# A change to a kernel

A Trainium2 kernel in Tile for eight cores. Each change is traced through the code before it is run; then its result is given, and at the end why.

## The inputs

From the reference program:

~~~python
D_MODEL = 1024
BATCH = 1
SEQ = 2048
DEPTH = 2
CHUNK = 64
HEAD_DIM = 64
ROPE_THETA = 10000.0
EPS = 1e-6
NEG_INF = -1e30
A_Q_HEADS = 8
A_KV_HEADS = 2
A_WINDOW = 128
A_WIN_CHUNKS = A_WINDOW // CHUNK
B_HEADS = 8
B_PREV_CHUNKS = 8
B_MAX_REL = 128
C_HEADS = 8
C_V_DIM = 2 * HEAD_DIM
Q_BLOCK = 128
A_Q = A_Q_HEADS * HEAD_DIM
A_KV = A_KV_HEADS * HEAD_DIM
A_W = A_Q
B_W = B_HEADS * HEAD_DIM
EVEN_IN = A_Q + 2 * A_KV + A_W + 4 * B_W
EVEN_MIX = A_W + B_W
C_QK = C_HEADS * 2 * HEAD_DIM
C_W = C_HEADS * C_V_DIM
ODD_IN = 2 * C_QK + 2 * C_W
N_EVEN = (DEPTH + 1) // 2
N_ODD = DEPTH // 2
EVEN_SIZES = (A_Q, A_KV, A_KV, A_W, B_W, B_W, B_W, B_W)
kernel_name = "chunk_causal_hybrid_swa_relbias_diffattn"
_drawn_inputs = setup_float32
def setup_float32(seed: int = 0) -> dict:
    key = jax.random.key(0)
    ks = jax.random.split(key, 24)
    f32 = jnp.float32
    def gain(k, shape):
        return jnp.ones(shape, f32) + 0.02 * jax.random.normal(k, shape, f32)
    return {
        "x": jax.random.normal(ks[0], (BATCH, SEQ, D_MODEL), f32),
        "ev_norm": gain(ks[1], (N_EVEN, D_MODEL)),
        "ev_w_in": jax.random.normal(ks[2], (N_EVEN, D_MODEL, EVEN_IN), f32) * D_MODEL ** -0.5,
        "ev_w_out": jax.random.normal(ks[3], (N_EVEN, EVEN_MIX, D_MODEL), f32) * EVEN_MIX ** -0.5,
        "ev_a_q_norm": gain(ks[4], (N_EVEN, HEAD_DIM)),
        "ev_a_k_norm": gain(ks[5], (N_EVEN, HEAD_DIM)),
        "ev_a_sinks": jax.random.normal(ks[6], (N_EVEN, A_Q_HEADS), f32),
        "ev_b_q_norm": gain(ks[7], (N_EVEN, HEAD_DIM)),
        "ev_b_k_norm": gain(ks[8], (N_EVEN, HEAD_DIM)),
        "ev_b_rel_bias": 0.5 * jax.random.normal(ks[9], (N_EVEN, B_HEADS, 2 * B_MAX_REL + 1), f32),
        "od_norm": gain(ks[10], (N_ODD, D_MODEL)),
        "od_w_in": jax.random.normal(ks[11], (N_ODD, D_MODEL, ODD_IN), f32) * D_MODEL ** -0.5,
        "od_w_out": jax.random.normal(ks[12], (N_ODD, C_W, D_MODEL), f32) * C_W ** -0.5,
        "od_q_norm": gain(ks[13], (N_ODD, HEAD_DIM)),
        "od_k_norm": gain(ks[14], (N_ODD, HEAD_DIM)),
        "od_lambda_q1": 0.1 * jax.random.normal(ks[15], (N_ODD, HEAD_DIM), f32),
        "od_lambda_k1": 0.1 * jax.random.normal(ks[16], (N_ODD, HEAD_DIM), f32),
        "od_lambda_q2": 0.1 * jax.random.normal(ks[17], (N_ODD, HEAD_DIM), f32),
        "od_lambda_k2": 0.1 * jax.random.normal(ks[18], (N_ODD, HEAD_DIM), f32),
        "od_subln": gain(ks[19], (N_ODD, C_V_DIM)),
    }
def setup_float32(seed=0):
    import zlib
    import numpy as np
    out = dict(_drawn_inputs(seed))
    spreads = {}
    factors = {'ev_norm': 8.0,
     'ev_a_q_norm': 8.0,
     'ev_a_k_norm': 8.0,
     'ev_a_sinks': 8.0,
     'ev_b_q_norm': 8.0,
     'ev_b_k_norm': 8.0,
     'ev_b_rel_bias': 2.875,
     'od_norm': 3.695,
     'od_q_norm': 7.012,
     'od_k_norm': 7.223,
     'od_lambda_q1': 2.692,
     'od_lambda_k1': 3.707,
     'od_lambda_q2': 2.876,
     'od_lambda_k2': 5.849,
     'od_subln': 8.0}
    for name, (base, spread) in spreads.items():
        noise = np.random.default_rng([zlib.crc32(name.encode()), seed]).standard_normal(out[name].shape)
        drawn = base * np.exp(spread * noise) if base else spread * noise
        out[name] = __import__('jax').numpy.asarray(drawn.astype(out[name].dtype))
    for name, factor in factors.items():
        out[name] = (out[name] * factor).astype(out[name].dtype)
    return out
def setup_inputs():
    return {k: jnp.asarray(v).astype(jnp.bfloat16) for k, v in setup_float32(0).items()}
~~~

## The kernel

This version passes the check below.

~~~python
import math
import numpy as np
import concourse.bass as bass
import concourse.tile as tile
from concourse import mybir
from concourse.masks import make_identity
F32 = mybir.dt.float32
F16 = mybir.dt.float16
BF16 = mybir.dt.bfloat16
ACT = mybir.ActivationFunctionType
ALU = mybir.AluOpType
AX = mybir.AxisListType
S, D, P, NT = 2048, 1024, 128, 16
EPS = 1e-6
BIG = 60000.0
GROUPS = [list(range(8))]
EVEN_OFF = dict(aq=0, ak=512, av=640, ag=768, bq=1280, bk=1792, bv=2304, bg=2816)
def input_shard_spec():
    eight = ("core_a", "core_b", "hbm")
    return {
        "ev_a_sinks": (None, eight),
        "ev_b_rel_bias": (None, eight, None),
    }
def _tables():
    inv = 1.0 / (10000.0 ** (np.arange(0, 64, 2, dtype=np.float32) / np.float32(64)))
    ang = np.arange(S, dtype=np.float32)[:, None] * inv[None, :].astype(np.float32)
    cos, sin = np.cos(ang).astype(np.float32), np.sin(ang).astype(np.float32)
    tok = lambda a: np.ascontiguousarray(a.reshape(NT, P, 32).transpose(1, 0, 2))
    ch = np.arange(S) // 64
    oh16 = (ch[None, :] % 16 == np.arange(16)[:, None]).astype(np.float32)
    oh32 = (ch[None, :] == np.arange(32)[:, None]).astype(np.float32)
    qa = np.zeros((16, S), np.float32)
    qb = np.zeros((32, S), np.float32)
    for t in range(NT):
        for cq in (2 * t, 2 * t + 1):
            cols = slice(cq * 64, cq * 64 + 64)
            okA = {(cq - j) % 16 for j in range(3)}
            okB = {(cq - j) % 16 for j in range(9)}
            for j in range(16):
                qa[j, cols] = 0.0 if j in okA else -BIG
                qb[j, cols] = 0.0 if j in okB else -BIG
            for c in range(2 * t - 8, 2 * t - 2):
                qb[16 + c % 16, cols] = 1.0
    qc = np.where(np.arange(32)[:, None] <= ch[None, :], 0.0, -BIG).astype(np.float32)
    auxA = np.stack([qa, oh16 * BIG], 1)
    auxB = np.stack([qb, np.concatenate([oh16 * BIG, oh16], 0)], 1)
    auxC = np.zeros((64, 2, S), np.float32)
    auxC[0, 1] = 1.0
    auxC[1:33] = np.stack([qc, oh32 * BIG], 1)
    return tok(cos), tok(sin), auxA.astype(np.float16), auxB.astype(np.float16), auxC.astype(np.float16)
def kernel(tc, ins, outs):
    nc = tc.nc
    out = outs[0]
    cos_np, sin_np, auxA_np, auxB_np, auxC_np = _tables()
    cos_d = nc.inline_tensor(cos_np, name="cos_tab")
    sin_d = nc.inline_tensor(sin_np, name="sin_tab")
    auxA_d = nc.inline_tensor(auxA_np, name="aux_a")
    auxB_d = nc.inline_tensor(auxB_np, name="aux_b")
    auxC_d = nc.inline_tensor(auxC_np, name="aux_c")
    lam_init = 0.8 - 0.6 * math.exp(-0.3)
    V, A, G, PE = nc.vector, nc.scalar, nc.gpsimd, nc.tensor
    pid = nc.partition_id()
    from contextlib import ExitStack
    with ExitStack() as es:
        es.enter_context(nc.allow_non_contiguous_dma(reason="small gathers"))
        es.enter_context(nc.allow_low_precision(reason="fp16 operands"))
        cst = es.enter_context(tc.tile_pool(name="cst", bufs=1))
        wk = es.enter_context(tc.tile_pool(name="wk", bufs=3))
        sm = es.enter_context(tc.tile_pool(name="sm", bufs=6))
        l1s = ExitStack()
        l1p = l1s.enter_context(tc.tile_pool(name="l1p", bufs=1))
        xo = cst.tile([P, 2, D], BF16, name="xo")
        mhalf = cst.tile([P, 4], F32, name="mhalf")
        V.memset(mhalf[:], -0.5)
        warm = cst.tile([P, 1], F32, name="warm")
        A.activation(warm[:], mhalf[:, 0:1], ACT.Exp)
        g1 = cst.tile([P, D], BF16, name="g1", tag="gd")
        nc.sync.dma_start(out=xo[:, 0, :], in_=ins["x"][0, bass.ds(pid * 128, 128), :])
        A.dma_start(out=g1[:], in_=ins["ev_norm"][0].partition_broadcast(P))
        nc.sync.dma_start(out=xo[:, 1, :], in_=ins["x"][0, bass.ds(pid * 128 + 1024, 128), :])
        def bload(ap1d, n, name, q=G):
            t = cst.tile([P, n], BF16, name=name)
            q.dma_start(out=t[:], in_=ap1d.partition_broadcast(P))
            return t
        gaq = bload(ins["ev_a_q_norm"][0], 64, "gaq")
        gak = bload(ins["ev_a_k_norm"][0], 64, "gak")
        gbq = bload(ins["ev_b_q_norm"][0], 64, "gbq")
        gbk = bload(ins["ev_b_k_norm"][0], 64, "gbk")
        gq2 = bload(ins["od_q_norm"][0], 64, "gq2")
        gk2 = bload(ins["od_k_norm"][0], 64, "gk2")
        cosT = cst.tile([P, NT, 32], F32, name="cosT", tag="yr0")
        sinT = cst.tile([P, NT, 32], F32, name="sinT", tag="yr1")
        nc.sync.dma_start(out=cosT[:], in_=cos_d[:])
        nc.sync.dma_start(out=sinT[:], in_=sin_d[:])
        w1 = cst.tile([P, 8, 512], BF16, name="w1")
        w1v = ins["ev_w_in"][0].rearrange("(k p) n -> p k n", p=P)
        kvh = (pid // 4) * 64
        hq = pid * 64
        secs = [("aq", hq), ("bq", hq), ("ak", kvh), ("bk", hq), ("av", kvh), ("bv", hq), ("ag", hq), ("bg", hq)]
        for j, (nm, off) in enumerate(secs):
            nc.sync.dma_start(out=w1[:, :, j * 64:(j + 1) * 64], in_=w1v[:, :, bass.ds(off + EVEN_OFF[nm], 64)])
        idb = cst.tile([P, P], BF16, name="idb")
        make_identity(nc, idb[:])
        idh = cst.tile([P, P], F16, name="idh")
        V.tensor_copy(idh[:], idb[:])
        QK2 = cst.tile([P, 2, 2, S], F16, name="QK2")
        hT = [cst.tile([P, 1024], F16, name=f"hT{h}") for h in range(2)]
        yT = [cst.tile([P, 8, 128], F16, name=f"yT{h}") for h in range(2)]
        x2 = cst.tile([P, 2, D], F32, name="x2")
        def rms_scale(dst, ssq, inv_n, eps, n):
            t = sm.tile([P, n], F32, name="rms_t", tag=f"rms{n}")
            V.tensor_scalar(t[:], ssq, inv_n, eps, ALU.mult, ALU.add)
            G.tensor_tensor(dst, t[:], mhalf[:, 0:n], ALU.pow)
        def a2a(src, dst):
            with tc.collective(replica_groups=GROUPS, shared_outs=[dst[:]], sems=1) as cc:
                (recv,) = cc.sems
                inc = cc.remote_dma_broadcast_einops(dst[:], src[:], remote_sem=recv, rearrange="R p S c -> S p R c")
                cc.wait_inc(recv, inc, acquire=[dst[:]])
        def gather(src, dst):
            with tc.collective(replica_groups=GROUPS, shared_outs=[dst[:]], sems=1) as cc:
                (recv,) = cc.sems
                inc = cc.remote_dma_broadcast_einops(dst[:], src[:], remote_sem=recv, repeat="R p f -> S p R f")
                cc.wait_inc(recv, inc, acquire=[dst[:]])
        ps_ = es.enter_context(tc.tile_pool(name="ps1", bufs=1, space=bass.MemoryType.PSUM))
        class PS:
            def tile(self, shape, dt, name=None, tag=None):
                tag = tag or name
                return ps_.tile(shape, dt, name=name, tag=tag, bufs={"pj": 2, "S": 2}.get(tag, 1))
        ps = PS()
        hn = {}
        def norm(src, gain, h):
            h16 = wk.tile([P, D], F16, name="h16", bufs=1)
            ss = sm.tile([P, 1], F32, name="ss2")
            A.activation(h16[:], src, ACT.Square, accum_out=ss[:])
            rs = sm.tile([P, 1], F32, name="rs2")
            rms_scale(rs[:], ss[:], 1.0 / D, EPS, 1)
            V.scalar_tensor_tensor(h16[:], src, rs[:], gain[:], ALU.mult, ALU.mult)
            hn[h] = h16
        def norm_a(src, h):
            h16 = wk.tile([P, D], F16, name="h16", bufs=1)
            ss = sm.tile([P, 1], F32, name="ss2")
            A.activation(h16[:], src, ACT.Square, accum_out=ss[:])
            rs = sm.tile([P, 1], F32, name="rs2")
            rms_scale(rs[:], ss[:], 1.0 / D, EPS, 1)
            hn[h] = (h16, rs)
        def norm_b(src, gain, h):
            h16, rs = hn[h]
            V.scalar_tensor_tensor(h16[:], src, rs[:], gain[:], ALU.mult, ALU.mult)
            hn[h] = h16
        def spread(h, dst):
            h16 = hn[h]
            th = ps.tile([P, 8, P], F16, name="thp", tag="pt")
            for k in range(8):
                PE.transpose(th[:, k, :], h16[:, k * P:(k + 1) * P], idh[:])
            A.copy(hT[h][:], th[:].rearrange("p k c -> p (k c)"))
            gather(hT[h], dst)
        hA1 = [cst.tile([P, 8, 1024], F16, name=f"hB{h}", tag=f"xh{h}") for h in range(2)]
        for h in range(2):
            norm(xo[:, h, :], g1, h)
            spread(h, hA1[h])
        QKa = l1p.tile([P, 2, S], F16, name="QKa")
        QKb = l1p.tile([P, 2, S], F16, name="QKb")
        V.memset(QKa[64:128], 0.0)
        V.memset(QKb[0:64], 0.0)
        nc.sync.dma_start(out=QKa[64:80], in_=auxA_d[:])
        nc.sync.dma_start(out=QKb[0:32], in_=auxB_d[:])
        rel = ins["ev_b_rel_bias"]
        T = nc.dram_tensor("rel_ext", [1, 384], BF16)
        r1 = rel[0, 0:1, :]
        nc.sync.dma_start(out=T[0:1, 0:256], in_=r1[:, 1:257])
        nc.sync.dma_start(out=T[0, 256:383].unsqueeze(1), in_=r1[0, 256:257].partition_broadcast(127))
        biasn = l1p.tile([P, 256], BF16, name="biasn")
        hk = wk.tile([P, 256], BF16, name="hk", tag="th", bufs=2)
        nc.sync.dma_start(out=hk[:], in_=bass.AP(T[:].tensor, 0, [[1, P], [1, 256]]))
        V.tensor_copy(biasn[:], hk[:, ::-1])
        cfb = cst.tile([P, 1], BF16, name="cfb")
        V.memset(cfb[:], 1.0)
        nc.sync.dma_start(out=cfb[16:32], in_=r1[0, 256:257].partition_broadcast(16))
        V.tensor_scalar(QKb[0:32, 0, :], QKb[0:32, 0, :], cfb[0:32], None, ALU.mult)
        sinkb = cst.tile([P, 1], BF16, name="sinkb")
        nc.sync.dma_start(out=sinkb[:], in_=ins["ev_a_sinks"][0].partition_broadcast(P))
        sink = cst.tile([P, 1], F32, name="sink")
        V.tensor_copy(sink[:], sinkb[:])
        nsk = cst.tile([P, 2], F32, name="nsk")
        V.memset(nsk[:], 3.0e38)
        V.tensor_scalar(nsk[:, 0:1], sinkb[:], -1.0, None, ALU.mult)
        def rope_tables(gq, gk, nm, pool):
            g = cst.tile([P, 2, 64], F32, name="gt" + nm)
            gn = cst.tile([P, 2, 64], F32, name="gn" + nm)
            V.tensor_scalar(g[:, 0, :], gq[:], 0.125, None, ALU.mult)
            V.tensor_copy(g[:, 1, :], gk[:])
            V.tensor_scalar(gn[:, :, 0:32], g[:, :, 32:64], -1.0, None, ALU.mult)
            V.tensor_copy(gn[:, :, 32:64], g[:, :, 0:32])
            c = pool.tile([P, NT, 2, 64], F32, name="C" + nm)
            s = pool.tile([P, NT, 2, 64], F32, name="Sn" + nm)
            for j in range(2):
                for tab, gg, dst in ((cosT, g, c), (sinT, gn, s)):
                    V.tensor_tensor(
                        dst[:, :, j, :].rearrange("p t (h d) -> p t h d", h=2),
                        tab[:].unsqueeze(2).to_broadcast([P, NT, 2, 32]),
                        gg[:, j, :].rearrange("p (h d) -> p h d", h=2).unsqueeze(1).to_broadcast([P, NT, 2, 32]),
                        ALU.mult)
            return c, s
        C1, S1 = rope_tables(gaq, gak, "1", l1p)
        gb = cst.tile([P, 2, 64], F32, name="gb")
        V.tensor_scalar(gb[:, 0, :], gbq[:], 0.125, None, ALU.mult)
        V.tensor_copy(gb[:, 1, :], gbk[:])
        w2 = cst.tile([P, 8, 512], BF16, name="w2")
        w2v = ins["od_w_in"][0].rearrange("(k p) n -> p k n", p=P)
        for j in range(4):
            nc.sync.dma_start(out=w2[:, :, j * 128:(j + 1) * 128], in_=w2v[:, :, bass.ds(pid * 128 + j * 1024, 128)])
        wo1 = cst.tile([P, 8, D], BF16, name="wo1", tag="wo")
        nc.sync.dma_start(out=wo1[0:64], in_=ins["ev_w_out"][0, 0:512, :].rearrange("(r p) n -> p r n", p=64))
        nc.sync.dma_start(out=wo1[64:128], in_=ins["ev_w_out"][0, 512:1024, :].rearrange("(r p) n -> p r n", p=64))
        g2 = cst.tile([P, D], BF16, name="g2", tag="gd")
        nc.sync.dma_start(out=g2[:], in_=ins["od_norm"][0].partition_broadcast(P))
        sub = bload(ins["od_subln"][0], 128, "sub", nc.sync)
        for m in range(2):
            nc.sync.dma_start(out=QK2[0:64, m], in_=auxC_d[:])
        subs = cst.tile([P, 128], F32, name="subs")
        V.tensor_scalar(subs[:], sub[:], 0.5 * (1.0 - lam_init), None, ALU.mult)
        lqs = [bload(ins["od_lambda_" + n][0], 64, "l" + n, nc.sync) for n in ("q1", "k1", "q2", "k2")]
        lsum = cst.tile([P, 2], F32, name="lsum")
        ltmp = cst.tile([P, 64], F32, name="ltmp")
        for j in range(2):
            V.tensor_tensor(ltmp[:], lqs[2 * j][:], lqs[2 * j + 1][:], ALU.mult)
            V.tensor_reduce(lsum[:, j:j + 1], ltmp[:], AX.X, ALU.add)
        lexp = cst.tile([P, 2], F32, name="lexp")
        A.activation(lexp[:], lsum[:], ACT.Exp)
        nlam = cst.tile([P, 1], F32, name="nlam")
        V.tensor_tensor(nlam[:], lexp[:, 1:2], lexp[:, 0:1], ALU.subtract)
        V.tensor_scalar(nlam[:], nlam[:], -lam_init, None, ALU.add)
        yr = [cst.tile([P, 8, 128], F16, name=f"yr{h}", tag=f"yr{h}") for h in range(2)]
        V1 = l1p.tile([P, NT, 128], F16, name="V1")
        V2 = cst.tile([P, NT, 130], F16, name="V2")
        V.memset(V2[:, :, 128:130], 1.0)
        SG = cst.tile([P, NT, 128], F16, name="SG")
        hA = [cst.tile([P, 8, 1024], F16, name=f"hA{h}", tag=f"xh{h}") for h in range(2)]
        def qk_norm(pj, eps):
            sq = wk.tile([P, 256], F32, name="sq", bufs=2)
            A.activation(sq[:], pj[:, 0:256], ACT.Square)
            ss = sm.tile([P, 4], F32, name="ss")
            V.tensor_reduce(ss[:], sq[:].rearrange("p (g d) -> p g d", g=4), AX.X, ALU.add)
            rs = sm.tile([P, 4], F32, name="rs")
            rms_scale(rs[:], ss[:], 1.0 / 64, eps, 4)
            qn = wk.tile([P, 4, 64], F32, name="qn", bufs=2)
            V.tensor_tensor(qn[:], pj[:, 0:256].rearrange("p (g d) -> p g d", g=4),
                            rs[:].unsqueeze(2).to_broadcast([P, 4, 64]), ALU.mult)
            return qn
        def put_qk(ps, qk16, dlo, dhi, t):
            tq = ps.tile([P, 2, P], F16, name="tq", tag="x")
            for j in range(2):
                PE.transpose(tq[:, j, :], qk16[:, j * 128:(j + 1) * 128], idh[:])
            c = slice(t * P, (t + 1) * P)
            V.tensor_copy(dlo[0:64, :, c], tq[0:64])
            A.copy(dhi[64:128, :, c], tq[64:128])
        st = {}
        rt2 = []
        dr = {}
        def live(t):
            return 0 <= t < NT
        def project1(t, ks):
            if not live(t):
                return
            if ks[0] == 0:
                st[t] = dict(pj=ps.tile([P, 512], F32, name="pj"))
            pj = st[t]["pj"]
            for k in ks:
                PE.matmul(pj[:], hA1[t // 8][:, t % 8, k * P:(k + 1) * P], w1[:, k, :], start=(k == 0), stop=(k == 7))
        def squares1(t):
            if not live(t):
                return
            d = st[t]
            d["sq"] = wk.tile([P, 256], F32, name="sq", bufs=2)
            A.activation(d["sq"][:], d["pj"][:, 0:256], ACT.Square)
        def gates1(t):
            if not live(t):
                return
            d = st[t]
            A.activation(V1[:, t, :], d["pj"][:, 256:384], ACT.Copy, scale=0.5)
            d["th"] = wk.tile([P, 128], F32, name="th", bufs=2)
            A.activation(d["th"][:], d["pj"][:, 384:512], ACT.Tanh, scale=0.5)
            ss = sm.tile([P, 4], F32, name="ss")
            V.tensor_reduce(ss[:], d["sq"][:].rearrange("p (g d) -> p g d", g=4), AX.X, ALU.add)
            d["rs"] = sm.tile([P, 4], F32, name="rs")
            rms_scale(d["rs"][:], ss[:], 1.0 / 64, EPS, 4)
        def swish1(t):
            if not live(t):
                return
            d = st[t]
            d["sg"] = wk.tile([P, 128], F32, name="sg", bufs=6)
            V.scalar_tensor_tensor(d["sg"][:], d["th"][:], 1.0, d["pj"][:, 384:512], ALU.add, ALU.mult)
        def rotate1(t):
            if not live(t):
                return
            d = st[t]
            qn = wk.tile([P, 4, 64], F32, name="qn", bufs=2)
            V.tensor_tensor(qn[:], d["pj"][:, 0:256].rearrange("p (g d) -> p g d", g=4),
                            d["rs"][:].unsqueeze(2).to_broadcast([P, 4, 64]), ALU.mult)
            qk16 = wk.tile([P, 2, 2, 64], F16, name="qk16")
            q4 = qn[:].rearrange("p (a b) d -> p a b d", a=2)
            G.tensor_tensor(qk16[:, :, 1, :], q4[:, :, 1, :], gb[:], ALU.mult)
            t1 = wk.tile([P, 2, 64], F32, name="t1", bufs=2)
            t2 = wk.tile([P, 2, 64], F32, name="t2", bufs=2)
            G.tensor_tensor(t1[:], q4[:, :, 0, :], C1[:, t], ALU.mult)
            for h in range(2):
                G.tensor_tensor(t2[:, :, h * 32:h * 32 + 32], q4[:, :, 0, 32 - h * 32:64 - h * 32],
                                S1[:, t, :, h * 32:h * 32 + 32], ALU.mult)
            G.tensor_tensor(qk16[:, :, 0, :], t1[:], t2[:], ALU.add)
            d["qk"] = qk16
        def turn1(t):
            if live(t):
                put_qk(ps, st[t]["qk"][:].rearrange("p a b d -> p (a b d)"), QKa, QKb, t)
        def geom1(t):
            n0 = max(0, t - 1)
            nn = (t + 1 - n0) * P
            f0 = max(0, t - 4)
            nf = max(0, (t - 1 - f0)) * P
            return n0, nn, f0, nf, 256 - nn, 512 - nn, 512 + nf
        def score1(t):
            if not live(t):
                return
            n0, nn, f0, nf, a0, b0, b1 = geom1(t)
            Sx = ps.tile([P, 1024], F32, name="Sx", tag="S")
            q = slice(t * P, (t + 1) * P)
            PE.matmul(Sx[:, a0:256], QKa[:, 0, q], QKa[:, 1, n0 * P:(t + 1) * P], start=True, stop=True)
            PE.matmul(Sx[:, b0:512], QKb[:, 0, q], QKb[:, 1, n0 * P:(t + 1) * P], start=True, stop=False)
            PE.matmul(Sx[:, b0:512], idb[:], biasn[:, 256 - nn:256], start=False, stop=True)
            if nf:
                PE.matmul(Sx[:, 512:b1], QKb[:, 0, q], QKb[:, 1, f0 * P:f0 * P + nf], start=True, stop=True)
            st[t]["S"] = Sx
        def peaks1(t):
            if not live(t):
                return
            n0, nn, f0, nf, a0, b0, b1 = geom1(t)
            Sx = st[t]["S"]
            nm = sm.tile([P, 2], F32, name="nm")
            V.tensor_reduce(nm[:, 0:1], Sx[:, a0:256], AX.X, ALU.max, negate=True)
            V.tensor_reduce(nm[:, 1:2], Sx[:, b0:b1], AX.X, ALU.max, negate=True)
            V.tensor_tensor(nm[:], nm[:], nsk[:], ALU.min)
            st[t]["nm"] = nm
        def exps1(t):
            if not live(t):
                return
            n0, nn, f0, nf, a0, b0, b1 = geom1(t)
            d = st[t]
            Sx, nm = d["S"], d["nm"]
            d["p"] = p = wk.tile([P, 1024], F16, name="p1", bufs=2)
            d["l"] = l = sm.tile([P, 2], F32, name="l")
            d["es"] = es = sm.tile([P, 1], F32, name="es")
            A.activation(p[:, a0:256], Sx[:, a0:256], ACT.Exp, bias=nm[:, 0:1], accum_out=l[:, 0:1])
            A.activation(p[:, b0:b1], Sx[:, b0:b1], ACT.Exp, bias=nm[:, 1:2], accum_out=l[:, 1:2])
            A.activation(es[:], sink[:], ACT.Exp, bias=nm[:, 0:1])
        def sums1(t):
            if not live(t):
                return
            d = st[t]
            V.tensor_tensor(d["l"][:, 0:1], d["l"][:, 0:1], d["es"][:], ALU.add)
            d["r"] = sm.tile([P, 2], F32, name="r")
            V.reciprocal(d["r"][:], d["l"][:])
        def flip1(t):
            if not live(t):
                return
            n0, nn, f0, nf, a0, b0, b1 = geom1(t)
            d = st[t]
            cols = [a0 + i * P for i in range(nn // P)] + [b0 + i * P for i in range(nn // P)] + [512 + i * P for i in range(nf // P)]
            d["pt"] = ps.tile([P, 8, P], F16, name="pt")
            for i, c in enumerate(cols):
                PE.transpose(d["pt"][:, i, :], d["p"][:, c:c + P], idh[:])
        def land1(t):
            if not live(t):
                return
            n0, nn, f0, nf, a0, b0, b1 = geom1(t)
            n = 2 * (nn // P) + nf // P
            d = st[t]
            d["pts"] = wk.tile([P, 8, P], F16, name="pts", bufs=2)
            A.copy(d["pts"][:, 0:n, :], d["pt"][:, 0:n, :])
        def mix1(t):
            if not live(t):
                return
            n0, nn, f0, nf, a0, b0, b1 = geom1(t)
            d = st[t]
            kts = [n0 + i for i in range(nn // P)] * 2 + [f0 + i for i in range(nf // P)]
            na, n = nn // P, len(kts)
            o = ps.tile([P, 128], F32, name="o", tag="x")
            for i in range(n):
                lo = 0 if i < na else 64
                PE.matmul(o[:, lo:lo + 64], d["pts"][:, i, :], V1[:, kts[i], lo:lo + 64],
                          start=(i == 0 or i == na), stop=(i == na - 1 or i == n - 1))
            d["y"] = y = wk.tile([P, 128], F16, name="y1")
            for j in range(2):
                c = slice(j * 64, j * 64 + 64)
                V.scalar_tensor_tensor(y[:, c], o[:, c], d["r"][:, j:j + 1], d["sg"][:, c], ALU.mult, ALU.mult)
        def tail1(t):
            if not live(t):
                return
            y = st.pop(t)["y"]
            ty = ps.tile([P, P], F16, name="ty", tag="x")
            PE.transpose(ty[:], y[:], idh[:])
            dr[t] = ty
        def drop1(t):
            if live(t):
                V.tensor_copy(yT[t // 8][:, t % 8, :], dr.pop(t)[:])
        pos = {}
        def out1(h, n, tag):
            pos[h, n] = po = ps.tile([P, 512], F32, name="po", tag=tag)
            c = slice(n * 512, (n + 1) * 512)
            for k in range(8):
                PE.matmul(po[:], yr[h][:, k, :], wo1[:, k, c], start=(k == 0), stop=(k == 7))
        def add1(h, n):
            c = slice(n * 512, (n + 1) * 512)
            V.tensor_tensor(x2[:, h, c], pos.pop((h, n))[:], xo[:, h, c], ALU.add)
        def project2(t, ks):
            if not live(t):
                return
            if ks[0] == 0:
                st[t] = dict(pj=ps.tile([P, 512], F32, name="pj", tag=("pj", "S")[t % 2]))
            pj = st[t]["pj"]
            for k in ks:
                PE.matmul(pj[:], hA[t // 8][:, t % 8, k * P:(k + 1) * P], w2[:, k, :], start=(k == 0), stop=(k == 7))
        def gates2(t):
            if not live(t):
                return
            d = st[t]
            sq = wk.tile([P, 256], F32, name="sq", bufs=2)
            A.activation(sq[:], d["pj"][:, 0:256], ACT.Square)
            A.copy(V2[:, t, 0:128], d["pj"][:, 256:384])
            th = wk.tile([P, 128], F32, name="th", bufs=2)
            A.activation(th[:], d["pj"][:, 384:512], ACT.Tanh, scale=0.5)
            ss = sm.tile([P, 4], F32, name="ss")
            V.tensor_reduce(ss[:], sq[:].rearrange("p (g d) -> p g d", g=4), AX.X, ALU.add)
            d["rs"] = sm.tile([P, 4], F32, name="rs")
            rms_scale(d["rs"][:], ss[:], 1.0 / 64, EPS, 4)
            sg = wk.tile([P, 128], F32, name="sg", bufs=6)
            V.scalar_tensor_tensor(sg[:], th[:], 1.0, d["pj"][:, 384:512], ALU.add, ALU.mult)
            V.tensor_tensor(SG[:, t, :], sg[:], subs[:], ALU.mult)
        def rotate2(t):
            if not live(t):
                return
            C2, S2 = rt2
            d = st[t]
            qn = wk.tile([P, 4, 64], F32, name="qn", bufs=2)
            V.tensor_tensor(qn[:], d["pj"][:, 0:256].rearrange("p (g d) -> p g d", g=4),
                            d["rs"][:].unsqueeze(2).to_broadcast([P, 4, 64]), ALU.mult)
            q4 = qn[:].rearrange("p (a b) d -> p a b d", a=2)
            t1 = wk.tile([P, 2, 2, 64], F32, name="u1", tag="t1", bufs=2)
            t2 = wk.tile([P, 2, 2, 64], F32, name="u2", tag="t2", bufs=2)
            bc = lambda a, n: a.unsqueeze(2).to_broadcast([P, 2, 2, n])
            for hh, E in ((0, G), (1, V)):
                E.tensor_tensor(t2[:, :, :, hh * 32:hh * 32 + 32], q4[:, :, :, 32 - hh * 32:64 - hh * 32],
                                bc(S2[:, t, :, hh * 32:hh * 32 + 32], 32), ALU.mult)
            V.tensor_tensor(t1[:], q4, bc(C2[:, t], 64), ALU.mult)
            qk16 = wk.tile([P, 256], F16, name="qk16b", tag="qk16")
            G.tensor_tensor(qk16[:], t1[:].rearrange("p a b d -> p (a b d)"), t2[:].rearrange("p a b d -> p (a b d)"), ALU.add)
            d["qk"] = qk16
        def turn2(t):
            if not live(t):
                return
            qk16 = st.pop(t)["qk"]
            tq = ps.tile([P, 2, P], F16, name="tq", tag="x")
            for j in range(2):
                PE.transpose(tq[:, j, :], qk16[:, j * 128:(j + 1) * 128], idh[:])
            c = slice(t * P, (t + 1) * P)
            for m in range(2):
                A.copy(QK2[64:128, m, :, c], tq[m * 64:m * 64 + 64])
        def step1(s):
            land1(s - 5)
            gates1(s - 1)
            project1(s, (0, 1, 2))
            drop1(s - 6)
            sums1(s - 5)
            turn1(s - 2)
            swish1(s - 1)
            if s == 15:
                add1(0, 0)
                add1(0, 1)
            exps1(s - 4)
            if s == 15:
                norm_a(x2[:, 0, :], 0)
            project1(s, (3, 4))
            score1(s - 3)
            rotate1(s - 1)
            if s == 16:
                norm_b(x2[:, 0, :], g2, 0)
                spread(0, hA[0])
            if s == 13:
                a2a(yT[0], yr[0])
            mix1(s - 5)
            peaks1(s - 3)
            project1(s, (5, 6, 7))
            squares1(s)
            flip1(s - 4)
            tail1(s - 5)
            if s == 14:
                out1(0, 0, "S")
                out1(0, 1, "pt")
        rt2.extend(rope_tables(gq2, gk2, "2", cst))
        with tc.manual_schedule(engines={mybir.EngineType.PE, mybir.EngineType.Activation, mybir.EngineType.DVE, mybir.EngineType.Pool}):
            def step2(s_):
                project2(s_, (0, 1, 2, 3, 4, 5, 6))
                turn2(s_ - 3)
                project2(s_, (7,))
                gates2(s_)
                rotate2(s_ - 1)
            LAP = 2
            for s_ in range(NT + 6):
                step1(s_)
                if s_ >= NT + 6 - LAP:
                    step2(s_ - (NT + 6 - LAP))
            a2a(yT[1], yr[1])
            for s_ in range(LAP, NT):
                step2(s_)
                if s_ == LAP:
                    out1(1, 0, "S")
                    out1(1, 1, "pt")
                    add1(1, 0)
                    add1(1, 1)
                    norm_a(x2[:, 1, :], 1)
                    norm_b(x2[:, 1, :], g2, 1)
                if s_ == LAP + 1:
                    spread(1, hA[1])
        l1s.close()
        wo2 = cst.tile([P, 8, D], BF16, name="wo2", tag="wo")
        nc.sync.dma_start(out=wo2[:], in_=ins["od_w_out"][0].rearrange("(r p) n -> p r n", p=P))
        l2p = es.enter_context(tc.tile_pool(name="l2p", bufs=1, reuse_waits="tile"))
        wc = es.enter_context(tc.tile_pool(name="wc", bufs=2, reuse_waits="tile"))
        yT2 = [l2p.tile([P, 8, 128], F16, name=f"zT{h}") for h in range(2)]
        yr2 = [l2p.tile([P, 8, 128], F16, name=f"zr{h}") for h in range(2)]
        fin = [l2p.tile([P, D], BF16, name=f"fin{h}") for h in range(2)]
        s2 = {}
        def unit_list(i):
            return [(i, k0, min(i + 1, k0 + 4)) for k0 in range(0, i + 1, 4)]
        def scores2(u):
            i, k0, k1 = u
            d = s2.setdefault(i, {})
            w = (k1 - k0) * P
            q = slice(i * P, (i + 1) * P)
            d["S"] = Sx = ps.tile([P, 2, 512], F32, name="Sa", tag="S")
            for m in range(2):
                PE.matmul(Sx[:, m, 0:w], QK2[:, m, 0, q], QK2[:, m, 1, k0 * P:k1 * P], start=True, stop=True)
        def peaks2(u):
            i, k0, k1 = u
            d = s2[i]
            w = (k1 - k0) * P
            n = i // 4 + 1
            if k0 == 0:
                d["nm16"] = sm.tile([P, 2], F16, name="nm16")
                if n > 1:
                    d["nm"] = sm.tile([P, 2, 4], F32, name="nm2")
            dst = d["nm"][:, :, k0 // 4] if n > 1 else d["nm16"][:]
            V.tensor_reduce(dst, d["S"][:, :, 0:w], AX.X, ALU.max, negate=True)
            if k1 == i + 1 and n > 1:
                V.tensor_reduce(d["nm16"][:], d["nm"][:, :, 0:n], AX.X, ALU.min)
        def row2(i):
            d = s2[i]
            for m in range(2):
                PE.matmul(d["S"][0:1, 0, m * P:(m + 1) * P], d["nm16"][:, m:m + 1], idh[:], start=True, stop=True)
        def seat2(i):
            A.copy(QK2[0:1, :, 0, i * P:(i + 1) * P], s2[i].pop("S")[0:1, 0, 0:256].rearrange("p (m c) -> p m c", m=2))
        def flip2(u, m):
            i, k0, k1 = u
            q = slice(i * P, (i + 1) * P)
            St = ps.tile([P, 4, P], F32, name="St", tag="pj")
            for k in range(k0, k1):
                PE.matmul(St[:, k - k0, :], QK2[:, m, 1, k * P:(k + 1) * P], QK2[:, m, 0, q], start=True, stop=True)
            pm = wc.tile([P, 4, P], F16, name="pm", bufs=6)
            A.activation(pm[:, 0:k1 - k0], St[:, 0:k1 - k0], ACT.Exp)
            return pm
        def mix2(u, m, pm):
            i, k0, k1 = u
            d = s2[i]
            if "o" not in d:
                d["o"] = ps.tile([P, 260], F32, name="o", tag=("x", "pt")[rank[i] % 2])
            for k in range(k0, k1):
                PE.matmul(d["o"][:, m * 130:m * 130 + 129], pm[:, k - k0, :], V2[:, k, 0:129],
                          start=(k == 0 and m == 0), stop=(k == i and m == 1))
        def blend2(i):
            d = s2[i]
            o = d["o"]
            w = sm.tile([P, 4], F32, name="w2s")
            A.activation(w[:, 0:1], o[:, 128:129], ACT.Copy, scale=nlam[:])
            A.copy(w[:, 1:2], o[:, 258:259])
            A.activation(w[:, 2:3], o[:, 128:129], ACT.Copy, scale=math.sqrt(EPS))
            t2 = wc.tile([P, 128], F32, name="t2b", bufs=2)
            A.activation(t2[:], o[:, 130:258], ACT.Copy, scale=w[:, 0:1])
            A.activation(w[:, 3:4], w[:, 2:3], ACT.Square, scale=w[:, 1:2])
            d["w"], d["t2"] = w, t2
        def join2(i):
            d = s2[i]
            d["oc"] = oc = wc.tile([P, 128], F32, name="oc", bufs=3)
            V.scalar_tensor_tensor(oc[:], d["o"][:, 0:128], d["w"][:, 1:2], d["t2"][:], ALU.mult, ALU.add)
            d["ep"] = d["w"][:, 3:4]
        def scale2(i):
            d = s2[i]
            jk = wc.tile([P, 128], F32, name="jk", bufs=1)
            ss = sm.tile([P, 1], F32, name="sso")
            A.activation(jk[:], d["oc"][:], ACT.Square, accum_out=ss[:])
            d["og"] = og = wc.tile([P, 128], F32, name="og", bufs=2)
            G.tensor_tensor(og[:], d["oc"][:], SG[:, i, :], ALU.mult)
            t = sm.tile([P, 1], F32, name="rst")
            G.tensor_scalar(t[:], ss[:], 1.0 / 128, d["ep"], ALU.mult, ALU.add)
            rs = sm.tile([P, 1], F32, name="rso")
            G.tensor_tensor(rs[:], t[:], mhalf[:, 0:1], ALU.pow)
            d["f"] = rs
        def shape2(i):
            d = s2[i]
            d["y"] = y = wc.tile([P, 128], F16, name="y2", bufs=6)
            G.tensor_scalar(y[:], d["og"][:], d["f"][:], None, ALU.mult)
        def tail2(grp):
            ty = ps.tile([P, 4, P], F16, name="ty2", tag="S")
            for n, i in enumerate(grp):
                PE.transpose(ty[:, n, :], s2.pop(i)["y"][:], idh[:])
            s2["ty", grp] = ty
        def drop2(grp):
            i = grp[0]
            A.copy(yT2[i // 8][:, i % 8:i % 8 + len(grp), :], s2.pop(("ty", grp))[:, 0:len(grp)])
        fa = [cst.tile([P, 2, 8, 512], BF16, name=f"fa{h}", tag=f"xh{h}") for h in range(2)]
        po2 = {}
        def out2(h, n, ks):
            c = slice(n * 512, (n + 1) * 512)
            if ks[0] == 0:
                po2[h, n] = ps.tile([P, 512], F32, name="po2", tag="S")
            po = po2[h, n]
            for k in ks:
                PE.matmul(po[:], yr2[h][:, k, :], wo2[:, k, c], start=(k == 0), stop=(k == 7))
            if ks[-1] == 7:
                V.tensor_tensor(fin[h][:, c], po[:], x2[:, h, c], ALU.add)
        def deliver(h, n):
            c = slice(n * 512, (n + 1) * 512)
            gather(fin[h][:, c], fa[h][:, n])
            ov = out[0, h * 1024:(h + 1) * 1024, c].rearrange("(r p) d -> p r d", p=P)
            nc.sync.dma_start(out=ov, in_=fa[h][:, n])
        order = list(range(8)) + list(range(15, 7, -1))
        rank = {i: n for n, i in enumerate(order)}
        clans = [(0, 1, 2, 3), (4, 5, 6, 7), (12, 13, 14, 15), (9, 10, 11), (8,)]
        units = [u for i in order for u in unit_list(i)]
        NU = len(units)
        AHEAD = 6
        plan = {}
        def at_tick(j, kind, f, *a):
            plan.setdefault((j, kind), []).append((f, a))
        def fire(j, kind):
            for f, a in plan.pop((j, kind), []):
                f(*a)
        LO, HI = (0, 1, 2, 3), (4, 5, 6, 7)
        def arrive(j, grp):
            drop2(grp)
            if 7 in grp:
                a2a(yT2[0], yr2[0])
                for n in range(2):
                    at_tick(j + 4 + 3 * n, "pe", out2, 0, n, LO)
                    at_tick(j + 5 + 3 * n, "pe", out2, 0, n, HI)
                    at_tick(j + 6 + 3 * n, "pe", deliver, 0, n)
            if grp == clans[-1]:
                a2a(yT2[1], yr2[1])
                for n in range(2):
                    out2(1, n, LO + HI)
                    deliver(1, n)
        def ask(a, j):
            if a < NU:
                u = units[a]
                scores2(u)
                peaks2(u)
                if u[2] == u[0] + 1:
                    at_tick(j + 2, "mid", row2, u[0])
                    at_tick(j + 2, "mid", seat2, u[0])
        with tc.manual_schedule(engines={mybir.EngineType.PE, mybir.EngineType.Activation, mybir.EngineType.DVE, mybir.EngineType.Pool}):
            step2(NT)
            for a in range(AHEAD):
                fire(a - AHEAD, "mid")
                ask(a, a - AHEAD)
                if a in (1, 3):
                    step2(NT + (a + 1) // 2)
            j, held = 0, None
            while j < NU or held or plan:
                now = []
                for m in range(2):
                    if j < NU:
                        now.append(flip2(units[j], m))
                    if held:
                        mix2(held[0], m, held[1][m])
                    if m == 0:
                        fire(j, "mid")
                fire(j, "pe")
                fire(j, "act")
                ask(j + AHEAD, j)
                fire(j, "dve")
                if held and held[0][2] == held[0][0] + 1:
                    i = held[0][0]
                    at_tick(j + 1, "act", blend2, i)
                    at_tick(j + 1, "dve", join2, i)
                    at_tick(j + 2, "act", scale2, i)
                    at_tick(j + 2, "dve", shape2, i)
                    for grp in clans:
                        if i == max(grp, key=lambda t: rank[t]):
                            at_tick(j + 4, "pe", tail2, grp)
                            at_tick(j + 4, "act", arrive, j + 4, grp)
                held = (units[j], now) if j < NU else None
                j += 1
~~~

## The check

Each version is built for the chip and then run in the instruction-level simulator with its race detector on. The run must end, and the outputs must be finite and agree with the reference within bounds. A version can fail by a data race, a semaphore race, a deadlock, NaN or inf, wrong values, a read of memory that it has not written, or a refusal by the build. The simulator fills memory that was never written with NaN and refuses most reads of bytes that still belong to an earlier tile. Tile gives a tile its slot at its first write; tiles of one tag take their slots in the order in which the code first writes them, while other ready work may be reordered; a deadlock over slots is found when the kernel is built.

## Change 1, to the kernel above

~~~diff
--- before.py
+++ after.py
@@ -136,20 +136,27 @@
             rms_scale(rs[:], ss[:], 1.0 / D, EPS, 1)
             V.scalar_tensor_tensor(h16[:], src, rs[:], gain[:], ALU.mult, ALU.mult)
             hn[h] = h16
-        def norm_a(src, h):
-            h16 = wk.tile([P, D], F16, name="h16", bufs=1)
-            ss = sm.tile([P, 1], F32, name="ss2")
-            A.activation(h16[:], src, ACT.Square, accum_out=ss[:])
+        nsq = {}
+        def power(h, n):
+            if n == 0:
+                nsq[h] = (wk.tile([P, D], F16, name="h16", bufs=1), sm.tile([P, 2], F32, name="ss4"))
+            h16, ss = nsq[h]
+            c = slice(n * 512, (n + 1) * 512)
+            A.activation(h16[:, c], x2[:, h, c], ACT.Square, accum_out=ss[:, n:n + 1])
+        def norm_a(h):
+            h16, ss = nsq[h]
+            st_ = sm.tile([P, 1], F32, name="ss2")
+            V.tensor_tensor(st_[:], ss[:, 0:1], ss[:, 1:2], ALU.add)
             rs = sm.tile([P, 1], F32, name="rs2")
-            rms_scale(rs[:], ss[:], 1.0 / D, EPS, 1)
+            rms_scale(rs[:], st_[:], 1.0 / D, EPS, 1)
             hn[h] = (h16, rs)
         def norm_b(src, gain, h):
             h16, rs = hn[h]
             V.scalar_tensor_tensor(h16[:], src, rs[:], gain[:], ALU.mult, ALU.mult)
             hn[h] = h16
-        def spread(h, dst):
+        def spread(h, dst, tag="pt"):
             h16 = hn[h]
-            th = ps.tile([P, 8, P], F16, name="thp", tag="pt")
+            th = ps.tile([P, 8, P], F16, name="thp", tag=tag)
             for k in range(8):
                 PE.transpose(th[:, k, :], h16[:, k * P:(k + 1) * P], idh[:])
             A.copy(hT[h][:], th[:].rearrange("p k c -> p (k c)"))
@@ -368,7 +375,7 @@
             for i, c in enumerate(cols):
                 PE.transpose(d["pt"][:, i, :], d["p"][:, c:c + P], idh[:])
         def land1(t):
-            if not live(t):
+            if not live(t) or "pts" in st[t]:
                 return
             n0, nn, f0, nf, a0, b0, b1 = geom1(t)
             n = 2 * (nn // P) + nf // P
@@ -414,7 +421,7 @@
             if not live(t):
                 return
             if ks[0] == 0:
-                st[t] = dict(pj=ps.tile([P, 512], F32, name="pj", tag=("pj", "S")[t % 2]))
+                st[t] = dict(pj=ps.tile([P, 512], F32, name="pj", tag=("pj", "pj", "pt")[t % 3] if t < 8 else "S"))
             pj = st[t]["pj"]
             for k in ks:
                 PE.matmul(pj[:], hA[t // 8][:, t % 8, k * P:(k + 1) * P], w2[:, k, :], start=(k == 0), stop=(k == 7))
@@ -435,7 +442,7 @@
             V.scalar_tensor_tensor(sg[:], th[:], 1.0, d["pj"][:, 384:512], ALU.add, ALU.mult)
             V.tensor_tensor(SG[:, t, :], sg[:], subs[:], ALU.mult)
         def rotate2(t):
-            if not live(t):
+            if t not in st or "qk" in st[t]:
                 return
             C2, S2 = rt2
             d = st[t]
@@ -454,71 +461,66 @@
             G.tensor_tensor(qk16[:], t1[:].rearrange("p a b d -> p (a b d)"), t2[:].rearrange("p a b d -> p (a b d)"), ALU.add)
             d["qk"] = qk16
         def turn2(t):
-            if not live(t):
+            if t not in st or "qk" not in st[t]:
                 return
             qk16 = st.pop(t)["qk"]
-            tq = ps.tile([P, 2, P], F16, name="tq", tag="x")
+            tq = ps.tile([P, 2, P], F16, name="tq", tag="x" if t < 8 else "pj")
             for j in range(2):
                 PE.transpose(tq[:, j, :], qk16[:, j * 128:(j + 1) * 128], idh[:])
             c = slice(t * P, (t + 1) * P)
             for m in range(2):
                 A.copy(QK2[64:128, m, :, c], tq[m * 64:m * 64 + 64])
+        def regain(h, tags):
+            for n in range(2):
+                out1(h, n, tags[n])
+                add1(h, n)
+                power(h, n)
+            norm_a(h)
         def step1(s):
             land1(s - 5)
             gates1(s - 1)
             project1(s, (0, 1, 2))
             drop1(s - 6)
+            if s == 13:
+                a2a(yT[0], yr[0])
             sums1(s - 5)
             turn1(s - 2)
             swish1(s - 1)
-            if s == 15:
-                add1(0, 0)
-                add1(0, 1)
             exps1(s - 4)
             if s == 15:
-                norm_a(x2[:, 0, :], 0)
+                norm_b(x2[:, 0, :], g2, 0)
             project1(s, (3, 4))
             score1(s - 3)
             rotate1(s - 1)
-            if s == 16:
-                norm_b(x2[:, 0, :], g2, 0)
-                spread(0, hA[0])
-            if s == 13:
-                a2a(yT[0], yr[0])
             mix1(s - 5)
             peaks1(s - 3)
+            if s == 15:
+                spread(0, hA[0])
             project1(s, (5, 6, 7))
             squares1(s)
             flip1(s - 4)
             tail1(s - 5)
             if s == 14:
-                out1(0, 0, "S")
-                out1(0, 1, "pt")
+                land1(s - 4)
+                regain(0, ("S", "pt"))
         rt2.extend(rope_tables(gq2, gk2, "2", cst))
-        with tc.manual_schedule(engines={mybir.EngineType.PE, mybir.EngineType.Activation, mybir.EngineType.DVE, mybir.EngineType.Pool}):
-            def step2(s_):
-                project2(s_, (0, 1, 2, 3, 4, 5, 6))
-                turn2(s_ - 3)
-                project2(s_, (7,))
-                gates2(s_)
-                rotate2(s_ - 1)
-            LAP = 2
-            for s_ in range(NT + 6):
-                step1(s_)
-                if s_ >= NT + 6 - LAP:
-                    step2(s_ - (NT + 6 - LAP))
-            a2a(yT[1], yr[1])
-            for s_ in range(LAP, NT):
-                step2(s_)
-                if s_ == LAP:
-                    out1(1, 0, "S")
-                    out1(1, 1, "pt")
-                    add1(1, 0)
-                    add1(1, 1)
-                    norm_a(x2[:, 1, :], 1)
-                    norm_b(x2[:, 1, :], g2, 1)
-                if s_ == LAP + 1:
-                    spread(1, hA[1])
+        def step2(s_):
+            project2(s_, (0, 1, 2, 3, 4, 5, 6))
+            turn2(s_ - 3)
+            project2(s_, (7,))
+            gates2(s_)
+            rotate2(s_ - 1)
+        es.enter_context(tc.manual_schedule(engines={mybir.EngineType.PE, mybir.EngineType.Activation, mybir.EngineType.DVE, mybir.EngineType.Pool}))
+        for s_ in range(NT + 5):
+            step1(s_)
+            if s_ == NT + 3:
+                project2(0, tuple(range(8)))
+        drop1(NT - 1)
+        a2a(yT[1], yr[1])
+        gates2(0)
+        step2(1)
+        step2(2)
+        regain(1, ("S", "S"))
         l1s.close()
         wo2 = cst.tile([P, 8, D], BF16, name="wo2", tag="wo")
         nc.sync.dma_start(out=wo2[:], in_=ins["od_w_out"][0].rearrange("(r p) n -> p r n", p=P))
@@ -607,7 +609,7 @@
             d["y"] = y = wc.tile([P, 128], F16, name="y2", bufs=6)
             G.tensor_scalar(y[:], d["og"][:], d["f"][:], None, ALU.mult)
         def tail2(grp):
-            ty = ps.tile([P, 4, P], F16, name="ty2", tag="S")
+            ty = ps.tile([P, 4, P], F16, name="ty2", tag="pj")
             for n, i in enumerate(grp):
                 PE.transpose(ty[:, n, :], s2.pop(i)["y"][:], idh[:])
             s2["ty", grp] = ty
@@ -630,9 +632,9 @@
             gather(fin[h][:, c], fa[h][:, n])
             ov = out[0, h * 1024:(h + 1) * 1024, c].rearrange("(r p) d -> p r d", p=P)
             nc.sync.dma_start(out=ov, in_=fa[h][:, n])
-        order = list(range(8)) + list(range(15, 7, -1))
+        order = list(range(NT))
         rank = {i: n for n, i in enumerate(order)}
-        clans = [(0, 1, 2, 3), (4, 5, 6, 7), (12, 13, 14, 15), (9, 10, 11), (8,)]
+        clans = [(0, 1, 2, 3), (4, 5, 6, 7), (8, 9, 10, 11), (12, 13, 14), (15,)]
         units = [u for i in order for u in unit_list(i)]
         NU = len(units)
         AHEAD = 6
@@ -664,36 +666,67 @@
                 if u[2] == u[0] + 1:
                     at_tick(j + 2, "mid", row2, u[0])
                     at_tick(j + 2, "mid", seat2, u[0])
-        with tc.manual_schedule(engines={mybir.EngineType.PE, mybir.EngineType.Activation, mybir.EngineType.DVE, mybir.EngineType.Pool}):
-            step2(NT)
-            for a in range(AHEAD):
-                fire(a - AHEAD, "mid")
-                ask(a, a - AHEAD)
-                if a in (1, 3):
-                    step2(NT + (a + 1) // 2)
-            j, held = 0, None
-            while j < NU or held or plan:
-                now = []
-                for m in range(2):
-                    if j < NU:
-                        now.append(flip2(units[j], m))
-                    if held:
-                        mix2(held[0], m, held[1][m])
-                    if m == 0:
-                        fire(j, "mid")
-                fire(j, "pe")
-                fire(j, "act")
-                ask(j + AHEAD, j)
-                fire(j, "dve")
-                if held and held[0][2] == held[0][0] + 1:
-                    i = held[0][0]
-                    at_tick(j + 1, "act", blend2, i)
-                    at_tick(j + 1, "dve", join2, i)
-                    at_tick(j + 2, "act", scale2, i)
-                    at_tick(j + 2, "dve", shape2, i)
-                    for grp in clans:
-                        if i == max(grp, key=lambda t: rank[t]):
-                            at_tick(j + 4, "pe", tail2, grp)
-                            at_tick(j + 4, "act", arrive, j + 4, grp)
-                held = (units[j], now) if j < NU else None
-                j += 1
+        step2(3)
+        norm_b(x2[:, 1, :], g2, 1)
+        step2(4)
+        spread(1, hA[1], "S")
+        NA = 12
+        asked = 0
+        def ask_next(j, n=1):
+            nonlocal asked
+            for _ in range(n):
+                ask(asked, j)
+                asked += 1
+        tick = -30
+        for s_ in range(5, 8):
+            step2(s_)
+            fire(tick, "mid")
+            ask_next(tick, 1)
+            tick += 1
+        for s_ in range(8, 11):
+            turn2(s_ - 3)
+            if s_ == 8:
+                rotate2(7)
+            for _ in range(3):
+                fire(tick, "mid")
+                ask_next(tick, 1)
+                tick += 1
+        for _ in range(2):
+            fire(tick, "mid")
+            tick += 1
+        assert asked == NA
+        sown = {3: (8,), 4: (9,), 5: (10,), 6: (11,), 7: (12, 13), 8: (14, 15)}
+        j, held = 0, None
+        while j < NU or held or plan:
+            now = []
+            fire(j, "join")
+            for m in range(2):
+                if j < NU:
+                    now.append(flip2(units[j], m))
+                if held:
+                    mix2(held[0], m, held[1][m])
+                if m == 0:
+                    fire(j, "mid")
+            fire(j, "pe")
+            fire(j, "act")
+            for s_ in sown.get(j, ()):
+                step2(s_)
+            if 9 <= j <= 11:
+                rotate2(NT - 1)
+                turn2(j + 4)
+                ask_next(j, 3)
+            elif j > 11:
+                ask_next(j)
+            fire(j, "dve")
+            if held and held[0][2] == held[0][0] + 1:
+                i = held[0][0]
+                at_tick(j + 1, "join", blend2, i)
+                at_tick(j + 1, "join", join2, i)
+                at_tick(j + 2, "act", scale2, i)
+                at_tick(j + 2, "dve", shape2, i)
+                for grp in clans:
+                    if i == max(grp, key=lambda t: rank[t]):
+                        at_tick(j + 4, "pe", tail2, grp)
+                        at_tick(j + 4, "act", arrive, j + 4, grp)
+            held = (units[j], now) if j < NU else None
+            j += 1
~~~

### Trace

1. The diff, in order.
- `norm_a` is split: `power(h, n)` squares half of x2 into h16 (tag h16, bufs 1) and ss4; `norm_a(h)` adds the halves.
- `spread` takes a PSUM tag.
- `land1` skips when "pts" is already there.
- `project2` uses tags pj, pj, pt for t < 8 and S from t = 8.
- `rotate2` and `turn2` get guards on `st`; `turn2` takes tag pj for t >= 8.
- `regain` is new (out1, add1, power, norm_a).
- `step1` moves a2a, norm_b, spread and the half-0 add1.
- `manual_schedule` is entered once on `es`; the lap becomes project2(0).
- `tail2` goes from S to pj; `order` becomes ascending; `clans` changes.
- The last loop interleaves `step2` (`sown`) and asks units at a new pace.

2. Halved norm. `power(0,0)` first-writes h16 and columns 0:512; `power(0,1)` writes the rest, and each fills one column of ss4. `V.tensor_tensor(st_[:], ss[:, 0:1], ss[:, 1:2], ALU.add)` reads both after writing. x2 half c is written by `add1(h, n)` just before. Every byte has a writer.

3. PSUM at s = 14. Does "pt" block `out1(0,1,"pt")`? flip1(10) wrote pt in this step, and `land1(s - 4)` reads it before regain, so it is free. S: score1(11) holds one slot until exps1(11) at s = 15; Sx(10) was read by exps1(10) earlier in s = 14, so out1(0,0) has the second. At s = 15 land1(10) is skipped by the guard, spread(0) takes pt after po is added, and flip1(11) follows. pts(10) joins pts(9), already read by mix1(9); bufs 2 suffice.

4. Moved a2a. At s = 13 `drop1(7)` fills yT[0] block 7 before `a2a(yT[0], yr[0])`. The loop now ends at s = 20 with tail1(15), then `drop1(15)` precedes `a2a(yT[1], yr[1])`. Closed.

5. Early `project2`. t = 0 uses pj at s = 19, after rotate1(15) at s = 16. t = 0, 1 hold the two pj slots; t = 2 uses pt, free since land1(15) at s = 20. rotate2(0) in step2(1) and rotate2(1) in step2(2) free pj for t = 3 and 4. t = 5 finds pt free since rotate2(2) in step2(3). regain(1, S, S) runs add1 after each projection. wo2 shares tag wo with wo1, whose last reads are in regain(1), earlier in code. Closed.

6. Unit numbers for ascending order: i = 0..3 are units 0-3; i = 4..7 two each, 4-11; i = 8..11 three each, 12-23; i = 12 is 24-27, i = 13 is 28-31, i = 14 is 32-35, i = 15 is 36-39. NU = 40.

7. Pre-asks. After step2(5), turn2(2) has run and unit 0 is asked; units 1, 2 follow turn2(3), turn2(4). s_ = 8 turns 5 and asks 3-5 (i = 3, 4); s_ = 9 turns 6 and asks 6-8; s_ = 10 turns 7 and asks 9-11. Unit 11 is asked at tick -19, its seat is due at -17, and the two trailing fires cover -18 and -17. asked = 12 matches NA.

8. Late tiles. j = 3..8 run step2(8) to step2(15), with turn2(12) in the last. j = 9 runs rotate2(15), turn2(13); j = 10 turn2(14); j = 11 turn2(15). Units 12-14 (i = 8) at j = 9 need turn2(8), run at j = 6. project2 from t = 8 uses S with at most two live, and rotate2(15) frees the last before the asks of j = 9. Operands are in place. flip2 of unit 12 at j = 12 needs seat2(8), fired at mid of j = 11. Closed.

9. Three asks per tick: is S enough? At j = 9, units 12, 13 release after their peaks; 14 is last of i = 8 and holds a slot until mid of j = 11. At j = 10 units 15, 16, 17 pass through the other slot, and 17 holds it until mid of j = 12. At j = 11 mid frees 14's slot, and 18, 19, 20 use it. One free slot remains each time, with slots taken from a free pool. Closed.

10. S with `out2` in flight. `out2(0, n, LO)` allocates po2 from S in one tick and HI ends it in the next. Arrival: unit 11 (i = 7) is `held` at j = 12, so `arrive` is at tick 16; LO fires at 16 + 4 = 20 and 23, HI at 21 and 24. For j >= 12, the asked unit is j + 9.
First half: j = 18 asks unit 27 (last of i = 12), seated at mid of 20, before po2. j = 19 asks 28, not last, released by its peak. At 20 po2 takes one slot and unit 29 the other. It passes.

11. Second half. j = 22 asks unit 31 = (13, 12, 14); `u[2] == u[0] + 1` holds, so row2(13) and seat2(13) fire at mid of 24 and its S tile stays live until then. At j = 23 mid has nothing for unit 30. `fire(23, "pe")` runs `out2(0, 1, LO)`, which takes the other S slot; its tile lives until the HI matmuls and the add of `fire(24, "pe")`. Then `ask_next(23)` issues scores2 of unit 32, which needs a third S tile: `{"pj": 2, "S": 2}` gives two.

12. Can either slot free itself? Unit 31's tile needs row2(13), a PE matmul coded in tick 24, and seat2(13) on ACT. po2 needs the HI matmuls, also PE, tick 24. Both stand behind scores2(32) in PE order, and the code puts PE inside `manual_schedule`, so the order written is the order issued. The Trainium skill also states that matmuls start and complete in program order. Unit 32's matmul therefore waits for matmuls queued behind it.

13. Did the older order avoid this? There the ask was j + 6: at 22 unit 28, the first of i = 11, not last; unit 27, asked at 21, was seated at mid of 23. The new pace of j + 9 with ascending order puts a last unit at 22. The cycle is new.

14. Other points. tail2 in pj is read by drop2 in the same tick, and join2 moves beside blend2 before o's tag is needed again by i + 2. fa takes tag xh only after hA's last reads. Nothing here fails earlier.

15. Forecast: the slot cycle at tick 23 is independent of data and timing, since it follows from code order and two S slots. It should be found when slots are assigned at build, before any run.

Verdict before the run: it deadlocks (chance of passing: 5 in 100).

### Result

The version deadlocked.

~~~text
concourse.bass_interp.DeadlockException: Deadlock detected!
Tile Sa_3167 (needed by I-3168, InstMatmult from kernel.py::542) is waiting for a slot of tag 'S' of pool 'ps1' (bufs=2); all of that tag's slots are held by Sa_3126, po2_3153.
If the tiles on a line above must be live at the same time, raise bufs= for their tag or give some of them another tag.
Core 0, ins I-3169, InstMatmult from kernel.py::542 deadlocked waiting for instruction I-3168, InstMatmult from kernel.py::542 to start in instruction I-3169
Core 0, ins I-3172, InstTensorReduce from kernel.py::553 deadlocked waiting for instruction I-3168, InstMatmult from kernel.py::542 to complete in instruction I-3172
Core 0, ins I-3172, InstTensorReduce from kernel.py::553 deadlocked waiting for instruction I-3169, InstMatmult from kernel.py::542 to complete in instruction I-3172
Core 0, ins I-3176, InstMatmult from kernel.py::567 deadlocked waiting for instruction I-3169, InstMatmult from kernel.py::542 to start in instruction I-3176
Core 0, ins I-3177, InstMatmult from kernel.py::567 deadlocked waiting for instruction I-3176, InstMatmult from kernel.py::567 to start in instruction I-3177
Core 0, ins I-3178, InstMatmult from kernel.py::567 deadlocked waiting for instruction I-3177, InstMatmult from kernel.py::567 to start in instruction I-3178
Core 0, ins I-3179, InstMatmult from kernel.py::567 deadlocked waiting for instruction I-3176, InstMatmult from 
~~~

## Trying a fix

Steps 11 and 12 found this: Sa_3167 is unit 32's tile, needed by I-3168; holder Sa_3126 is unit 31's and po2_3153 is out2(0, 1)'s. The second projection must start off tick 23; spacing the halves by four ticks starts it at 24, after seat2(13).

~~~diff
--- before.py
+++ after.py
@@ -651,7 +651,7 @@
                 a2a(yT2[0], yr2[0])
                 for n in range(2):
-                    at_tick(j + 4 + 3 * n, "pe", out2, 0, n, LO)
-                    at_tick(j + 5 + 3 * n, "pe", out2, 0, n, HI)
-                    at_tick(j + 6 + 3 * n, "pe", deliver, 0, n)
+                    at_tick(j + 4 + 4 * n, "pe", out2, 0, n, LO)
+                    at_tick(j + 5 + 4 * n, "pe", out2, 0, n, HI)
+                    at_tick(j + 6 + 4 * n, "pe", deliver, 0, n)
             if grp == clans[-1]:
                 a2a(yT2[1], yr2[1])
~~~

Last units are asked at ticks 18, 22, 26 and 30, so a projection must not start at 19, 23, 27 or 31. The starts become 20 and 24: mid of 24 frees unit 31's slot, unit 33 takes the slot beside po2, and HI ends po2 at 25 before unit 34. No tile or byte is added. Tags pj, x and pt and the three qk16 buffers also count out; a fault hidden behind the deadlock remains the main risk. Chance of passing: 85 in 100.

The patched version passed the check.

The run confirms that starting the second `out2` at tick 24 removes the slot cycle, and that the lines which the deadlock hid pass in the simulator; the patched version was not run on a chip. Of the four ticks that the try rules out for a start, 31 is harmless: the last unit is 39, asked at tick 30, so `ask` does nothing at 31 and no third tile waits. The patch cures the fault and adds no wait. It gives up the place of the second half's projection and its `deliver`, each one tick later in code order. Seating i = 13 before `po2` opens would be another place to mend.

## Why change 1 failed

The rule, from the message and from PE's written order under `manual_schedule`: the two holders of tag `S` must not both need an instruction ordered behind the waiting one. Before change 1 the same projection also opened at tick 23, but the ask at tick 22 was unit 28, not a last one, and unit 27, asked at 21, was seated at mid of 23. Only `po2` then held a slot whose release stood behind the next ask in PE order; unit 28's tile needed only its peak, which does not.

On a chip. The build stops while the instructions are being ordered, so no program exists and nothing reaches a chip.

The trace in hindsight. Steps 11 and 12 decided it, and they hold: unit 31 is seated at tick 24, `po2` opens at 23, and unit 32 is asked at 23. The counts under them hold too: step 6 gives i = 13 units 28 to 31, and step 10 has `out2` at ticks 20, 21, 23 and 24. Step 13 rightly names what changed, and the message confirms the build-time finding of step 15. The build stopped at this cycle, so it ran none of the races or values that the other steps closed; the patched version, which keeps those lines but for the spacing of the second projection, shows no such fault in the simulator.

To carry over. When a change alters how fast or in what order tiles of a two-slot tag are asked for, list per tick every tile of that tag still live, including those released only by a later planned tick, and check that at least one of the two slots can be released without any instruction that is ordered behind the next tile's first write.
